# A change to a kernel

A Trainium2 kernel in Tile. Each change is traced through the code before it is run; then its result is given, and at the end why.

## The inputs

From the reference program:

~~~python
D_MODEL = 1024
BATCH = 1
SEQ = 1024
DEPTH = 2
CHUNK = 64
Q_BLOCK = 128
N_EVEN = (DEPTH + 1) // 2
N_ODD = DEPTH // 2
A_HEADS = 4
A_DK = 128
A_DV = 128
CONV_WIDTH = 4
B_HEADS = 4
B_DH = 128
IDX_HEADS = 8
IDX_DIM = 64
TOPK_MAX = 256
C_HEADS = 4
C_DH = 128
D_HEADS = 4
D_DK = 128
D_DV = 128
REL_BUCKETS = 32
REL_MAX_DIST = 128
D_FF = ((8 * D_MODEL // 3 + 255) // 256) * 256
A_QKV_W = 2 * A_HEADS * A_DK + A_HEADS * A_DV
B_W = B_HEADS * B_DH
EVEN_WIDTHS = (A_QKV_W, A_HEADS * A_DV, A_HEADS, A_HEADS, B_W, B_W, B_W, IDX_HEADS * IDX_DIM, IDX_DIM, IDX_HEADS)
EVEN_IN = A_QKV_W + A_HEADS * A_DV + 2 * A_HEADS + 3 * B_W + IDX_HEADS * IDX_DIM + IDX_DIM + IDX_HEADS
MIX_EVEN = A_HEADS * A_DV + B_HEADS * B_DH
C_W = C_HEADS * C_DH
ODD_WIDTHS = (C_W, C_W, C_W, D_HEADS * D_DK, D_HEADS * D_DK, D_HEADS * D_DV, D_HEADS * D_DV)
ODD_IN = 3 * C_W + 2 * D_HEADS * D_DK + 2 * D_HEADS * D_DV
MIX_ODD = C_HEADS * C_DH + D_HEADS * D_DV
def setup_inputs(seed: int = 0) -> dict:
    key = jax.random.key(seed)
    ks = jax.random.split(key, 16)
    f32 = jnp.float32
    def normal(k, shape, scale):
        return jax.random.normal(k, shape, f32) * scale
    x = normal(ks[0], (BATCH, SEQ, D_MODEL), 1.0)
    norm_g = 1.0 + normal(ks[1], (DEPTH, 4, D_MODEL), 0.02)
    w_in_even = normal(ks[2], (N_EVEN, D_MODEL, EVEN_IN), D_MODEL ** -0.5)
    conv_w_even = normal(ks[3], (N_EVEN, CONV_WIDTH, A_QKV_W), CONV_WIDTH ** -0.5)
    a_log_even = jnp.log(jax.random.uniform(ks[4], (N_EVEN, A_HEADS), f32, 1.0, 16.0))
    dt = jnp.exp(jax.random.uniform(ks[5], (N_EVEN, A_HEADS), f32, math.log(1e-3), math.log(1e-1)))
    dt_bias_even = dt + jnp.log(-jnp.expm1(-dt))
    a_norm_even = 1.0 + normal(ks[6], (N_EVEN, A_DV), 0.02)
    w_out_even = normal(ks[7], (N_EVEN, MIX_EVEN, D_MODEL), MIX_EVEN ** -0.5)
    rel_bias = normal(ks[8], (REL_BUCKETS, B_HEADS), 0.5)
    w_in_odd = normal(ks[9], (N_ODD, D_MODEL, ODD_IN), D_MODEL ** -0.5)
    lb_logits = normal(ks[10], (DEPTH, D_HEADS * D_DK), 0.1)
    d_norm_odd = 1.0 + normal(ks[11], (N_ODD, D_DV), 0.02)
    w_out_odd = normal(ks[12], (N_ODD, MIX_ODD, D_MODEL), MIX_ODD ** -0.5)
    w_gate = normal(ks[13], (DEPTH, D_MODEL, D_FF), D_MODEL ** -0.5)
    w_up = normal(ks[14], (DEPTH, D_MODEL, D_FF), D_MODEL ** -0.5)
    w_down = normal(ks[15], (DEPTH, D_FF, D_MODEL), D_FF ** -0.5)
    return {"x": x, "norm_g": norm_g, "w_in_even": w_in_even, "conv_w_even": conv_w_even,
            "a_log_even": a_log_even, "dt_bias_even": dt_bias_even, "a_norm_even": a_norm_even,
            "w_out_even": w_out_even, "rel_bias": rel_bias, "w_in_odd": w_in_odd,
            "lb_logits": lb_logits, "d_norm_odd": d_norm_odd, "w_out_odd": w_out_odd,
            "w_gate": w_gate, "w_up": w_up, "w_down": w_down}
def setup_inputs(seed=0):
    import zlib
    import numpy as np
    out = dict(_drawn_inputs(seed))
    spreads = {}
    factors = {'a_norm_even': 2.917, 'lb_logits': 8.0, 'd_norm_odd': 7.112}
    for name, (base, spread) in spreads.items():
        noise = np.random.default_rng([zlib.crc32(name.encode()), seed]).standard_normal(out[name].shape)
        drawn = base * np.exp(spread * noise) if base else spread * noise
        out[name] = __import__('jax').numpy.asarray(drawn.astype(out[name].dtype))
    for name, factor in factors.items():
        out[name] = (out[name] * factor).astype(out[name].dtype)
    return out
~~~

## The kernel

This version passes the check below. Parts that the changes do not touch are left out, as marked.

~~~python
import math
from collections import deque
from contextlib import ExitStack
from itertools import zip_longest
import numpy as np
import concourse.bass as bass
import concourse.tile as tile
from concourse import mybir
from concourse._compat import with_exitstack
F32 = mybir.dt.float32
F32R = mybir.dt.float32r
BF = mybir.dt.bfloat16
U32 = mybir.dt.uint32
AF = mybir.ActivationFunctionType
OP = mybir.AluOpType
AX = mybir.AxisListType.X
PSUM = bass.MemoryType.PSUM
DRAM = bass.MemoryType.DRAM
P = 128
S = 1024
D = 1024
HS = 512
NT = 4
KD = 8
DFF = 2816
NF = DFF // P
NH = 4
BIG = 1.0e30
FGROUPS = (4, 4, 4, 4, 4, 2)
ACT_BUFS = 8
PART_BUFS = 10
AHEAD = 100000
SKIP0 = 14
RATE1 = 1.5
U_QKV, U_KI, U_QI, U_QB, U_KB, U_VB, U_Z = 0, 12, 13, 17, 21, 25, 29
U_ODD = 33
U_QD, U_FD, U_ID, U_GD, U_QC, U_KC, U_VC = 33, 37, 41, 45, 49, 53, 57
U_OUT = 61
U_FFN = 77
FFN_STRIDE = 66
N_UNITS = U_FFN + 2 * FFN_STRIDE
C_ID, C_U, C_ONES = 0, 128, 256
C_COLS = 384
A_M = 0
A_M0T = 7 * 128
A_OH = 8 * 128
A_COLS = 8 * 128 + 384
A_MASKS = 8 * 128
D_M8 = 0
D_M4, D_M2, D_M1, D_MD = 128, 256, 384, 512
D_SCAN = 640
D_L = 1152
D_COLS = 1280
G_NG, G_CONV, G_LB, G_AB = 0, 64, 112, 120
G_COLS = 128
# ... lines 56 to 78 left out
    m8 = np.zeros((P, P), bool)
# ... lines 80 to 91 left out
class Trunk:
    def __init__(self, ctx, tc, ins, out, dbg=None):
# ... lines 94 to 97 left out
        pool = lambda name, bufs=1, **kw: ctx.enter_context(tc.tile_pool(name=name, bufs=bufs, **kw))
# ... lines 99 to 102 left out
        self.hp = pool("hp", 2)
# ... lines 104 to 106 left out
    def nm(self, s):
        self.n += 1
        return f"{s}_{self.n}"
    def t(self, pool, shape, tag, dt=F32, **kw):
        return pool.tile(shape, dt, tag=tag, name=self.nm(tag), **kw)
    def banks(self, **n):
        if self.ps is not None:
            self.ps.close()
        self.ps, self.shares = ExitStack(), n
        self.psum = self.ps.enter_context(self.tc.tile_pool(name=self.nm("ps"), bufs=1, space=PSUM))
    def mx(self, who):
        return self.t(self.psum, [P, 512], who, bufs=self.shares[who])
    def acc(self):
        return self.mx("acc")
# ... lines 121 to 126 left out
        self.ident, self.ut, self.ones = c(C_ID), c(C_U), c(C_ONES)
# ... lines 128 to 136 left out
        self.eps, self.lnscale, self.one = self.k[:, 1:2], self.k[:, 2:3], self.k[:, 3:4]
# ... lines 138 to 142 left out
        self.zs = two([HS, 512], "zs")
# ... lines 144 to 151 left out
    def first(self):
        return self.tc.high_priority(offset=AHEAD)
    def split(self, src, hi, lo, engines):
        nc = self.nc
        nc.scalar.activation(hi, src, AF.Copy)
        n = src.shape[-1] // len(engines)
        for i, e in enumerate(engines):
            c = slice(i * n, (i + 1) * n)
            i = e.tensor_tensor(out=lo[:, c], in0=src[:, c], in1=hi[:, c].bitcast(F32), op=OP.subtract)
            if e is nc.vector:
                self.last = i
        return hi, lo
    def behind(self, gen):
        with self.tc.issue_after(self.last.ins):
            return next(gen, self) is not self
    def pace(self):
        if self.slow is not None:
            self.due += self.rate
            while self.due >= 1.0 and self.slow is not None:
                self.due -= 1.0
                if not self.behind(self.slow):
                    self.slow = None
    def finish(self):
        while self.slow is not None:
            if not self.behind(self.slow):
                self.slow = None
    def spread(self, gen, rate):
        self.slow, self.rate, self.due = gen, rate, 0.0
    def sigmoid(self, dst, src):
        sc = self.nc.scalar
        sc.activation(dst, src, AF.Exp, scale=-1.0)
        sc.activation(dst, dst, AF.Ln, bias=self.one)
        sc.activation(dst, dst, AF.Exp, scale=-1.0)
    def silu(self, dst, src):
        nc = self.nc
        nc.vector.tensor_copy(dst, src)
        sig = self.t(self.hp, [P, HS + 3], "xp", bufs=1)[:, 0:HS]
        self.sigmoid(sig, dst)
        nc.vector.tensor_tensor(out=dst, in0=dst, in1=sig, op=OP.mult)
    def wload(self, u):
        nc = self.nc
        with self.first():
            raw = self.t(self.wp, [P, 1024], "wraw")
            nc.sync.dma_start(raw, self.ins["w_units"][u])
            hi, lo = (self.t(self.wp, [P, 1024], n, F32R) for n in ("whi", "wlo"))
            w = self.split(raw, hi, lo, (nc.gpsimd, nc.vector))
        self.pace()
        return w
    def mm3(self, out, l, r, start, stop):
        mm = self.nc.tensor.matmul
        mm(out, l[0], r[0], start=start, stop=False)
        mm(out, l[0], r[1], start=False, stop=False)
        mm(out, l[1], r[0], start=False, stop=stop)
    def dense_fm(self, u, y):
        w = self.wload(u)
        ps = self.acc()
        for k in range(KD):
            self.mm3(ps, [t[:, k * P:(k + 1) * P] for t in w], y[k], k == 0, k == KD - 1)
        return ps
    def dense_tm(self, u0, y):
        for t0 in range(0, NT, 2):
            ps = [self.acc() for _ in range(2)]
            for ui in range(4):
                w = self.wload(u0 + ui)
                for kk in range(2):
                    k = 2 * ui + kk
                    for i in range(2):
                        tt = t0 + i
                        self.mm3(ps[i], [t[:, tt * P:(tt + 1) * P] for t in y[k]],
                                 [t[:, kk * 512:(kk + 1) * 512] for t in w], k == 0, k == KD - 1)
            yield from enumerate(ps, t0)
    def rstd(self, pool, ss, n, width, tag):
        r = self.t(pool, [P, width], tag)
        self.nc.vector.tensor_scalar(r, ss, 1.0 / n, 1e-6, op0=OP.mult, op1=OP.add)
        o = self.t(pool, [P, width], tag + "o")
        self.nc.gpsimd.tensor_tensor(out=o, in0=r, in1=self.nhalf.broadcast_to([P, width]), op=OP.pow)
        return o
    def sumsq(self, acc, k, src):
        nc = self.nc
        if k == 0:
            acc = self.t(self.hp, [P, HS], "ssq")
            nc.scalar.activation(acc, src, AF.Square)
        else:
            sq = self.t(self.hp, [P, HS], "sq")
            nc.scalar.activation(sq, src, AF.Square)
            nc.vector.tensor_tensor(out=acc, in0=acc, in1=sq, op=OP.add)
        return acc
    def inv_rms(self, acc):
        nc = self.nc
        ps = self.acc()
        nc.tensor.matmul(ps, self.ones, acc, start=True, stop=True)
        r = self.t(self.hp, [P, HS], "rs", bufs=1)
        nc.scalar.activation(r, ps, AF.Ln, scale=1.0 / D, bias=self.eps)
        nc.scalar.activation(r, r, AF.Exp, scale=-0.5)
        return r
    def ng(self, l, i, k):
        c = G_NG + (l * 4 + i) * KD + k
        return self.gg[:, c:c + 1]
    def to_y(self, l, i, tiles, r):
        nc = self.nc
        y = []
        for k in range(KD):
            hi, lo = (self.t(self.yp, [P, HS], f"{n}{k}", F32R) for n in ("yhi", "ylo"))
            nc.vector.scalar_tensor_tensor(tiles[k], tiles[k], self.ng(l, i, k), r, op0=OP.mult, op1=OP.mult)
            nc.scalar.activation(hi, tiles[k], AF.Copy)
            e = nc.vector if k % 2 else nc.gpsimd
            e.tensor_tensor(out=lo, in0=tiles[k], in1=hi.bitcast(F32), op=OP.subtract)
            y.append((hi, lo))
        return y
    def part(self):
        if self.tail is not None:
            return self.t(self.tail, [P, HS], "tail")
        return self.t(self.ap, [P, HS], "part", bufs=PART_BUFS)
    def first_norm(self, half):
        with self.first():
            tiles, acc = [], None
            for k in range(KD):
                x = self.part()
                self.nc.sync.dma_start(x, self.ins["x"][k * P:(k + 1) * P, half * HS:(half + 1) * HS])
                acc = self.sumsq(acc, k, x)
                tiles.append(x)
            return self.to_y(0, 0, tiles, self.inv_rms(acc))
    def residual(self, l, i, src, dst, parts, acc, nxt, box):
        nc = self.nc
        with self.first():
            r = self.inv_rms(acc)
            acc = None
            for k in range(KD):
                p = parts[k]
                rows = slice(k * P, (k + 1) * P)
                h = self.t(self.hp, [P, HS], "hld")
                nc.sync.dma_start(h, src[rows])
                nc.vector.scalar_tensor_tensor(p, p, self.ng(l, i, k), r, op0=OP.mult, op1=OP.mult)
                nc.gpsimd.tensor_tensor(out=p, in0=p, in1=h, op=OP.add)
                nc.sync.dma_start(dst[rows], p)
                if nxt is not None:
                    acc = self.sumsq(acc, k, p)
        if nxt is not None:
            yield
            with self.first():
                r = self.inv_rms(acc)
            yield
            with self.first():
                box.append(self.to_y(*nxt, parts, r))
    def act(self, dt=F32):
        return self.t(self.ap, [P, HS], "act", dt, bufs=2 * ACT_BUFS)
    def outproj(self, l, half, box):
        nc = self.nc
        parts, cat, acc = [], [], None
        box.append(parts)
        with self.first():
            for k in range(KD):
                c = self.t(self.hp, [P, HS], "stage", bufs=2)
                nc.sync.dma_start(c, self.catT[l][k // 4][half][(k % 4) * P:(k % 4) * P + P])
                cat.append(self.split(c, self.act(F32R), self.act(F32R), (nc.vector,)))
# ... lines 307 to 366 left out
    def after_out(self, l, half, parts, box):
        cols = slice(half * HS, (half + 1) * HS)
        src = self.ins["x"][:, cols] if l == 0 else self.h[1][half]
        return self.residual(l, 1, src, self.h[2 * l][half], *parts, (l, 2), box)
    def after_ffn(self, l, half, parts, box):
        cols = slice(half * HS, (half + 1) * HS)
        dst = self.h[1][half] if l == 0 else self.out[:, cols]
        return self.residual(l, 3, self.h[2 * l][half], dst, *parts, (1, 0) if l == 0 else None, box)
    def fm_store(self, u, y, dst, r, func=AF.Copy, scale=1.0, dve=False):
        nc = self.nc
        ps = self.dense_fm(u, y)
        with self.first():
            s = self.t(self.hp, [P, HS], "stage", bufs=2)
            if dve:
                nc.vector.tensor_scalar(s, ps, scale, None, op0=OP.mult)
            elif func == AF.Silu:
                self.silu(s, ps)
            else:
                nc.scalar.activation(s, ps, func, scale=scale)
            nc.sync.dma_start(dst[r * P:(r + 1) * P], s)
    def tm_store(self, u0, y, dst, gain=None):
        nc = self.nc
        for tt, ps in self.dense_tm(u0, y):
            with self.first():
                s = self.t(self.hp, [P, HS], "stage", bufs=2)
                if gain is None:
                    nc.vector.tensor_copy(s, ps)
                else:
                    self.silu(s, ps)
                    s3 = s.rearrange("p (h d) -> p h d", h=NH)
                    nc.gpsimd.tensor_tensor(out=s3, in0=s3, in1=gain[:, None, :].broadcast_to([P, NH, P]), op=OP.mult)
                nc.sync.dma_start(dst[tt * P:(tt + 1) * P], s)
    def head_gain(self, pool, name):
        g = self.t(pool, [P, P], name)
        row = self.ins[name]
        self.nc.sync.dma_start(g, bass.AP(tensor=row.tensor, offset=row.offset, ap=[[0, P], [1, P]]))
        return g
# ... lines 404 to 410 left out
        ps = self.dense_fm(U_KI, y)
# ... lines 412 to 435 left out
        self.tm_store(U_Z, y, self.zs[half], gain=self.an)
    def proj_even_b(self, half, y):
        for r in range(4):
            self.fm_store(U_QI + r, y, self.qiT[half], r, dve=r % 2)
        for r in range(4):
            self.fm_store(U_QB + r, y, self.qbT[half], r, scale=P ** -0.5)
        for r in range(4):
            self.fm_store(U_KB + r, y, self.kbT[half], r, dve=True)
        self.tm_store(U_VB, y, self.vb[half])
    def proj_d(self, half, y):
        for r in range(4):
            self.fm_store(U_QD + r, y, self.qdT[half], r, func=AF.Silu)
        for r in range(4):
            self.fm_store(U_FD + r, y, self.fdT[half], r, dve=True)
        self.tm_store(U_ID, y, self.idv[half])
        self.tm_store(U_GD, y, self.gds[half], gain=self.dn)
    def proj_c(self, half, y):
        for r in range(4):
            self.fm_store(U_QC + r, y, self.qcT[half], r, scale=P ** -0.5)
        for r in range(4):
            self.fm_store(U_KC + r, y, self.kcT[half], r, dve=True)
        self.tm_store(U_VC, y, self.vc[half])
    def softplus(self, pool, dst, src, width, tag, scale=1.0):
        nc = self.nc
        a = self.t(pool, [P, width], tag)
        nc.scalar.activation(a, src, AF.Abs)
        nc.scalar.activation(a, a, AF.Exp, scale=-1.0)
        nc.scalar.activation(a, a, AF.Ln, bias=self.one)
        m = self.t(pool, [P, width], tag + "m")
        nc.vector.tensor_scalar(m, src, scale, 0.0, op0=OP.mult, op1=OP.max)
        nc.vector.tensor_tensor(out=dst, in0=m, in1=a, op=OP.add)
    def heads(self, t):
        return t.rearrange("p (h d) -> p h d", h=NH)
    def bc(self, col):
        return col[:, :, None].broadcast_to([P, NH, P])
    def deltanet_setup(self, pool):
        nc = self.nc
        am = self.t(pool, [P, A_MASKS], "sc")
        nc.sync.dma_start(am, self.ins["c_even"][:, 0:A_MASKS])
        self.am = self.t(pool, [P, A_MASKS], "am", BF)
        nc.vector.tensor_copy(self.am, am)
        self.state = None
        ab = self.gg[:, G_AB:G_AB + 8]
        self.nega = self.t(pool, [P, 4], "nega")
        nc.scalar.activation(self.nega, ab[:, 0:4], AF.Exp)
        nc.vector.tensor_scalar(self.nega, self.nega, -1.0, None, op0=OP.mult)
    def deltanet_gates(self, pool, half):
        nc = self.nc
        W = 16
# ... lines 485 to 491 left out
        g3 = g.rearrange("p (a b) -> p a b", b=4)
        nc.vector.tensor_tensor(out=g3, in0=g3, in1=self.nega[:, None, :].broadcast_to([P, 4, 4]), op=OP.mult)
        bz = self.t(pool, [P, 4, 4], "bz")
        nc.vector.tensor_copy(bz, ab[:, :, 4:8])
        beta = self.t(pool, [P, W], "beta")
        self.softplus(pool, beta, bz.rearrange("p a b -> p (a b)"), W, "gsp", scale=-1.0)
        nc.scalar.activation(beta, beta, AF.Exp, scale=-1.0)
        ps = self.mx("a")
        nc.tensor.matmul(ps[:, 0:W], self.ut, g, start=True, stop=True)
        gc = self.t(pool, [P, W], "gc")
        nc.vector.tensor_copy(gc, ps[:, 0:W])
        ps = self.mx("a")
        nc.tensor.matmul(ps[:, 0:W], self.ones, g, start=True, stop=True)
        gl = self.t(pool, [P, W], "gl")
        nc.vector.tensor_copy(gl, ps[:, 0:W])
        kds = self.t(pool, [P, W], "kds")
        nc.vector.tensor_tensor(out=kds, in0=gl, in1=gc, op=OP.subtract)
        nc.scalar.activation(kds, kds, AF.Exp)
        egl = self.t(pool, [P, W], "egl")
        nc.scalar.activation(egl, gl, AF.Exp)
        egc = self.t(pool, [P, W], "egc")
        nc.scalar.activation(egc, gc, AF.Exp)
        return dict(g=g, beta=beta, gc=gc, kds=kds, egl=egl, egc=egc)
    def deltanet_chunk(self, pool, half, ci, G, side):
        nc = self.nc
        v, sc, te, pe = nc.vector, nc.scalar, nc.tensor, nc.gpsimd
        col = lambda n: G[n][:, ci * 4:ci * 4 + 4]
        toks = slice(ci * P, (ci + 1) * P)
        T = lambda tag: self.act() if side else self.t(pool, [P, 512], tag)
        hd = self.heads
        mx = lambda: self.mx("b" if side else "a")
        qkv = []
        for i in range(3):
            x = hd(T(f"qkv{i}"))
            nc.sync.dma_start(x, self.qkvT[half][i * 512:(i + 1) * 512, toks].rearrange("(c p) t -> p c t", p=P))
            qkv.append(x)
        qn, kn, vT = qkv
        z = T("zt")
        nc.sync.dma_start(z, self.zs[half][toks])
        for i, (x, b) in enumerate(((qn, self.lnscale), (kn, None))):
            sq = T("sq")
            sc.activation(hd(sq), x, AF.Square)
            ps = mx()
            te.matmul(ps, self.ones, sq, start=True, stop=True)
            sc.activation(sq, ps, AF.Ln, bias=self.eps)
            sc.activation(sq, sq, AF.Exp, scale=-0.5, bias=b if b is not None else 0.0)
            self.last = v.tensor_tensor(out=x, in0=x, in1=hd(sq), op=OP.mult)
            yield
        gr = mx()
        gb = T("sq")
        pe.tensor_tensor(out=hd(gb), in0=self.ones[:, None, :].broadcast_to([P, NH, P]), in1=self.bc(col("g")), op=OP.mult)
        for h in range(NH):
            te.matmul(hd(gr)[:, h], hd(gb)[:, h], self.ut, start=True, stop=True)
        qd = T("qd")
        sc.activation(qd, gr, AF.Exp)
        dec = T("dec")
        self.last = v.tensor_tensor(out=hd(dec), in0=hd(gr), in1=self.bc(col("gc")), op=OP.subtract)
        yield
        pe.affine_select(hd(dec), hd(dec), [[0, NH], [1, P]], OP.is_ge, -BIG, base=0, channel_multiplier=-1)
        sc.activation(dec, dec, AF.Exp)
        pe.tensor_tensor(out=hd(qd), in0=hd(qd), in1=qn, op=OP.mult)
        nt = T("nt")
        pe.tensor_tensor(out=hd(nt), in0=hd(dec), in1=self.bc(col("beta")), op=OP.mult)
        kk = mx()
        for h in range(NH):
            te.matmul(hd(kk)[:, h], kn[:, h], kn[:, h], start=True, stop=True)
        v.tensor_tensor(out=nt, in0=kk, in1=nt, op=OP.mult)
        kq = mx()
        for h in range(NH):
            te.matmul(hd(kq)[:, h], kn[:, h], qn[:, h], start=True, stop=True)
        self.last = v.tensor_tensor(out=dec, in0=kq, in1=dec, op=OP.mult)
        yield
        qk = dec
        mask = lambda o: self.am[:, o:o + P][:, None, :].broadcast_to([P, NH, P])
        idb = self.ident[:, None, :].broadcast_to([P, NH, P])
        tt_ = T("tt")
        pe.tensor_tensor(out=hd(tt_), in0=hd(nt), in1=mask(A_M0T), op=OP.mult)
        pe.tensor_tensor(out=hd(tt_), in0=idb, in1=hd(tt_), op=OP.subtract)
        ps = mx()
        for h in range(NH):
            te.transpose(hd(ps)[:, h], hd(tt_)[:, h], self.ident)
        tn = T("tn")
        sc.activation(tn, ps, AF.Copy)
        y = T("y")
        for l in range(1, 6):
            ps = mx()
            for h in range(NH):
                te.matmul(hd(ps)[:, h], hd(nt)[:, h], hd(tn)[:, h], start=True, stop=True)
            self.last = v.tensor_tensor(out=hd(y), in0=hd(ps), in1=mask(A_M + l * P), op=OP.mult)
            yield
            ps = mx()
            for h in range(NH):
                te.matmul(hd(ps)[:, h], hd(y)[:, h], hd(tt_)[:, h], start=True, stop=True)
            self.last = v.tensor_tensor(out=tt_, in0=tt_, in1=ps, op=OP.subtract)
            yield
            w = P if l < 5 else 64
            ps = mx()
            for h in range(NH):
                te.transpose(hd(ps)[0:w, h, 0:w], hd(tt_)[0:w, h, 0:w], self.ident[0:w, 0:w])
            sc.activation(hd(tn)[0:w, :, 0:w], hd(ps)[0:w, :, 0:w], AF.Copy)
        ps = mx()
        for h in range(NH):
            te.matmul(hd(ps)[64:, h, 0:64], hd(nt)[0:64, h, 64:], hd(tn)[0:64, h, 0:64], start=True, stop=True)
        sc.activation(hd(y)[64:, :, 0:64], hd(ps)[64:, :, 0:64], AF.Copy)
        ps = mx()
        for h in range(NH):
            te.matmul(hd(ps)[0:64, h, 64:], hd(y)[64:, h, 0:64], hd(tt_)[64:, h, 64:], start=True, stop=True)
        up = hd(tt_)[0:64, :, 64:]
        self.last = v.tensor_tensor(out=up, in0=up, in1=hd(ps)[0:64, :, 64:], op=OP.subtract)
        yield
        ps = mx()
        for h in range(NH):
            te.transpose(hd(ps)[:, h], kn[:, h], self.ident)
        ke, kd = T("ke"), T("kd")
        v.tensor_tensor(out=hd(ke), in0=hd(ps), in1=self.bc(col("egc")), op=OP.mult)
        self.last = v.tensor_tensor(out=hd(kd), in0=hd(ps), in1=self.bc(col("kds")), op=OP.mult)
        yield
        ps = mx()
        for h in range(NH):
            te.transpose(hd(ps)[:, h], vT[:, h], self.ident)
        vt = T("nt")
        sc.activation(vt, ps, AF.Copy)
        ps = mx()
        for h in range(NH):
            te.matmul(hd(ps)[:, h], hd(ke)[:, h], hd(tt_)[:, h], start=True, stop=True)
        wT = ke
        sc.activation(wT, ps, AF.Copy, scale=-1.0)
        st = self.state
        ps = mx()
        for h in range(NH):
            te.matmul(hd(ps)[:, h], hd(tt_)[:, h], hd(vt)[:, h], start=True, stop=st is None)
            if st is not None:
                te.matmul(hd(ps)[:, h], hd(wT)[:, h], hd(st)[:, h], start=False, stop=True)
        vn = T("y")
        v.tensor_tensor(out=hd(vn), in0=hd(ps), in1=self.bc(col("beta")), op=OP.mult)
        po = mx()
        for h in range(NH):
            if st is not None:
                te.matmul(hd(po)[:, h], hd(qd)[:, h], hd(st)[:, h], start=True, stop=False)
            te.matmul(hd(po)[:, h], hd(qk)[:, h], hd(vn)[:, h], start=st is None, stop=True)
        if half * 4 + ci < 7:
            ps = mx()
            for h in range(NH):
                te.matmul(hd(ps)[:, h], hd(kd)[:, h], hd(vn)[:, h], start=True, stop=True)
            ns = self.t(pool, [P, 512], "state", bufs=2)
            if st is None:
                v.tensor_copy(ns, ps)
            else:
                for h in range(NH):
                    v.scalar_tensor_tensor(hd(ns)[:, h], hd(st)[:, h], col("egl")[:, h:h + 1], hd(ps)[:, h],
                                           op0=OP.mult, op1=OP.add)
            self.state = ns
        self.gated_out(T, mx, pool, po, z, self.catT[0][0][half], toks)
    def gated_out(self, T, mx, pool, po, z, dst, toks):
        nc = self.nc
        hd = self.heads
        o = T("sq")
        nc.scalar.activation(o, po, AF.Square)
        ss = self.t(pool, [P, 4], "oss")
        nc.vector.tensor_reduce(ss, hd(o), axis=AX, op=OP.add)
        r = self.rstd(pool, ss, P, 4, "ors")
        nc.gpsimd.tensor_tensor(out=hd(z), in0=hd(z), in1=self.bc(r), op=OP.mult)
        nc.vector.tensor_tensor(out=o, in0=po, in1=z, op=OP.mult)
        self.store_T(T("sq"), mx(), o, dst, toks)
    def store_T(self, oT, ps, o, dst, toks):
        nc = self.nc
        hd = self.heads
        for h in range(NH):
            nc.tensor.transpose(hd(ps)[:, h], hd(o)[:, h], self.ident)
        nc.scalar.activation(oT, ps, AF.Copy)
        nc.sync.dma_start(dst[:, toks].rearrange("(h p) t -> p h t", p=P), hd(oT))
    def dsa_setup(self, pool):
        nc = self.nc
        rb = self.t(pool, [32, NH], "rb")
        nc.sync.dma_start(rb, self.ins["rel_bias"])
        rbb = self.t(pool, [P, 512], "pt", bufs=2)[0:32, 0:P]
        oh = self.t(pool, [P, 1024], "lg")[0:32, 0:384]
        nc.sync.dma_start(oh, self.ins["c_even"][0:32, A_OH:A_OH + 384])
        for h in range(NH):
            nc.vector.tensor_copy(rbb, rb[:, h:h + 1].broadcast_to([32, P]))
            ps = self.mx("w")
            nc.tensor.matmul(ps[:, 0:384], rbb, oh, start=True, stop=True)
            bb = self.t(pool, [P, 1024], "sc")
            nc.vector.tensor_copy(bb[:, 0:384], ps[:, 0:384])
            nc.sync.dma_start(self.bvec[h], bb[:, 0:384])
        self.pen0 = self.t(pool, [P, 256], "pen0", BF)
        nc.vector.memset(self.pen0, 0.0)
        nc.vector.memset(self.pen0[0:64, 192:256], -BIG)
    def key_cols(self, dst, src, L, start=0):
        if start < HS:
            n0 = min(L, HS)
            self.nc.sync.dma_start(dst[:, start:n0], src[0][:, start:n0])
        if L > HS:
            self.nc.sync.dma_start(dst[:, HS:L], src[1][:, 0:L - HS])
    def key_rows(self, dst, src, h, L):
        n0 = min(L, HS)
        cols = slice(h * P, (h + 1) * P)
        r = lambda s, n: s[0:n, cols].rearrange("(b p) d -> p b d", p=P)
        self.nc.sync.dma_start(dst[:, 0:n0 // P, :], r(src[0], n0))
        if L > HS:
            self.nc.sync.dma_start(dst[:, 4:L // P, :], r(src[1], L - HS))
    def dsa_select(self, pool, t):
        nc = self.nc
        v, sc, te, pe = nc.vector, nc.scalar, nc.tensor, nc.gpsimd
        half, ti = divmod(t, 4)
        L = (t + 1) * P
        toks = slice(ti * P, (ti + 1) * P)
        pieces = [(o, min(512, L - o)) for o in range(0, L, 512)]
        rl = lambda: self.t(pool, [P, 512], "rl")
        if t in (2, 4):
            if t == 2:
                self.kih = self.t(pool, [P, 1024], "kih", F32R)
                self.kil = self.t(pool, [64, 1024], "kil", F32R)
            cs = slice(half * HS, half * HS + HS)
            ki = rl()
            for p0 in (0, 64):
                nc.sync.dma_start(ki[p0:p0 + 64], self.kiT[half])
            sc.activation(self.kih[:, cs], ki, AF.Copy)
            pe.tensor_tensor(out=self.kil[:, cs], in0=ki[0:64], in1=self.kih[0:64, cs].bitcast(F32), op=OP.subtract)
        kih = self.kih
        qs = self.t(pool, [P, 8 * P], "qi", F32R)
        src = self.qiT[half][:, toks].rearrange("(c p) t -> p c t", p=64)
        for i in range(2):
            qi = rl()
            for p0 in (0, 64):
                nc.sync.dma_start(self.heads(qi[p0:p0 + 64]), src[:, 4 * i:4 * i + 4])
            q = qs[:, i * 512:i * 512 + 512]
            sc.activation(q, qi, AF.Copy)
            pe.tensor_tensor(out=q[64:], in0=qi[64:], in1=q[64:].bitcast(F32), op=OP.subtract)
        wi = self.t(pool, [P, 8], "wi")
        v.tensor_scalar(wi, self.ab[:, t, 8:16], 8 ** -0.5, None, op0=OP.mult)
        s = self.t(pool, [P, 1024], "sc")
        for (o, n) in pieces:
            for h in range(8):
                ps = self.mx("w")
                qh = slice(h * P, (h + 1) * P)
                te.matmul(ps[:, :n], qs[:, qh], kih[:, o:o + n], start=True, stop=False)
                te.matmul(ps[:, :n], qs[0:64, qh], self.kil[:, o:o + n], start=False, stop=True)
                r = rl()
                sc.activation(r[:, :n], ps[:, :n], AF.Relu, scale=0.125)
                w = wi[:, h:h + 1]
                if h == 0:
                    v.tensor_scalar(s[:, o:o + n], r[:, :n], w, None, op0=OP.mult)
                else:
                    v.scalar_tensor_tensor(s[:, o:o + n], r[:, :n], w, s[:, o:o + n], op0=OP.mult, op1=OP.add)
                if h % 4 == 3:
                    yield
        v.memset(s[0:64, L - 64:L], -BIG)
        m8 = self.t(pool, [P, 8], "m8")
        for r in range(32):
            v.max(m8, s[:, :L])
            v.match_replace(s[:, :L], m8, s[:, :L], -3.0e38)
            if r % 2:
                yield
        self.pen = self.t(pool, [P, 1024], "pen", BF)
        v.tensor_scalar(self.pen[:, :L], s[:, :L], -2.0e38, -BIG, op0=OP.is_gt, op1=OP.mult)
        yield
    def dsa_attend(self, pool, t):
        nc = self.nc
        v, sc, te, pe = nc.vector, nc.scalar, nc.tensor, nc.gpsimd
        half, ti = divmod(t, 4)
        L = (t + 1) * P
        toks = slice(ti * P, (ti + 1) * P)
        pieces = [(o, min(512, L - o)) for o in range(0, L, 512)]
        pen = self.pen if t >= 2 else None
        qb = self.t(pool, [P, 4, P], "qb")
        nc.sync.dma_start(qb, self.qbT[half][:, toks].rearrange("(c p) t -> p c t", p=P))
        out = self.t(pool, [P, 512], "ob")
        sums = self.t(pool, [P, 4], "sums")
        near = min(L, 256)
        for h in range(NH):
            kT = self.t(pool, [P, 1024], "kT")
            self.key_cols(kT, [s_[h * P:(h + 1) * P] for s_ in self.kbT], L)
            vv = self.t(pool, [P, 8, P], "vv")
            self.key_rows(vv, self.vb, h, L)
            bp = self.t(pool, [P, 256], "bp", bufs=2)
            bv = self.bvec[h]
            nc.sync.dma_start(bp, bass.AP(tensor=bv.tensor, offset=bv.offset + 127, ap=[[383, P], [1, 256]]))
            pn = pen[:, L - near:L] if pen is not None else self.pen0[:, 256 - near:256]
            pe.tensor_tensor(out=bp[:, 256 - near:256], in0=bp[:, 256 - near:256], in1=pn, op=OP.add)
            lg = self.t(pool, [P, 1024], "lg")
            mxs = self.t(pool, [P, 4], "mxs")
            nm = 0
            for (o, n) in pieces:
                ps = self.mx("w")
                te.matmul(ps[:, :n], qb[:, h, :], kT[:, o:o + n], start=True, stop=True)
                far = max(0, min(n, L - near - o))
                for (a, b) in ((0, far), (far, n)):
                    if a == b:
                        continue
                    add = pen[:, o + a:o + b] if b <= far else bp[:, o + a - (L - 256):o + b - (L - 256)]
                    v.tensor_tensor_reduce(lg[:, o + a:o + b], ps[:, a:b], add, scale=1.0, scalar=-3.0e38,
                                           op0=OP.add, op1=OP.max, accum_out=mxs[:, nm:nm + 1])
                    nm += 1
            mneg = self.t(pool, [P, 1], "mneg")
            v.tensor_reduce(mneg, mxs[:, :nm], axis=AX, op=OP.max)
            v.tensor_scalar(mneg, mneg, -1.0, None, op0=OP.mult)
            sc.activation(lg[:, :L], lg[:, :L], AF.Exp, bias=mneg, accum_out=sums[:, h:h + 1])
            v.reciprocal(sums[:, h:h + 1], sums[:, h:h + 1])
            nb = L // P
            pts = []
            for b0 in range(0, nb, 4):
                nbb = min(4, nb - b0)
                ps = self.mx("w")
                for b in range(nbb):
                    te.transpose(ps[:, b * P:(b + 1) * P], lg[:, (b0 + b) * P:(b0 + b + 1) * P], self.ident)
                pt = self.t(pool, [P, 512], "pt", bufs=2)
                sc.activation(pt[:, :nbb * P], ps[:, :nbb * P], AF.Copy)
                pts += [pt[:, b * P:(b + 1) * P] for b in range(nbb)]
            po = self.mx("w")[:, 0:P]
            for b in range(nb):
                te.matmul(po, pts[b], vv[:, b, :], start=b == 0, stop=b == nb - 1)
            v.tensor_scalar(self.heads(out)[:, h], po, sums[:, h:h + 1], None, op0=OP.mult)
            yield
        self.store_T(self.t(pool, [P, 512], "pt", bufs=2), self.mx("w"), out, self.catT[0][1][half], toks)
    def stick(self, pool, half, h):
        nc = self.nc
        v, sc, te, pe = nc.vector, nc.scalar, nc.tensor, nc.gpsimd
        L = (half + 1) * HS
        q = self.t(pool, [P, HS], "qc")
        nc.sync.dma_start(q, self.qcT[half][h * P:(h + 1) * P])
        kT = self.t(pool, [P, 1024], "kc")
        self.key_cols(kT, [s_[h * P:(h + 1) * P] for s_ in self.kcT], L)
        vv = self.t(pool, [P, 8, P], "vc_")
# ... lines 816 to 819 left out
        nb = L // P
# ... lines 821 to 858 left out
        v, sc = nc.vector, nc.scalar
# ... lines 860 to 895 left out
    def hgrn_chunk(self, pool, half, ci):
        nc = self.nc
        v, sc, te, pe = nc.vector, nc.scalar, nc.tensor, nc.gpsimd
        hd = self.heads
        toks = slice(ci * P, (ci + 1) * P)
        T = lambda tag, **kw: self.t(pool, [P, 512], tag, **kw)
# ... lines 902 to 911 left out
        sc.activation(sp, sp, AF.Exp, scale=-1.0)
        sc.activation(sp, sp, AF.Ln, bias=self.one)
# ... lines 914 to 924 left out
        sc.activation(e, e, AF.Exp, scale=-1.0)
        sc.activation(e, e, AF.Ln, bias=self.one)
# ... lines 927 to 937 left out
        egl = self.t(pool, [P, NH, 1], "degl")
        v.tensor_copy(egl, hd(qg)[:, :, P - 1:P])
        pe.tensor_tensor(out=qg, in0=qg, in1=q, op=OP.mult)
        kd = T("kd")
# ... lines 942 to 977 left out
        ps = self.mx("a")
# ... lines 979 to 982 left out
        ps = self.mx("a")
# ... lines 984 to 987 left out
        st = self.dstate
# ... lines 989 to 993 left out
        if half * 4 + ci < 7:
# ... lines 995 to 998 left out
            if st is None:
                v.tensor_copy(ns, ps)
            else:
                for h in range(NH):
                    v.scalar_tensor_tensor(hd(ns)[:, h], hd(st)[:, h], egl[:, h], hd(ps)[:, h], op0=OP.mult, op1=OP.add)
            self.dstate = ns
        self.gated_out(T, lambda: self.mx("a"), pool, po, z, self.catT[1][1][half], toks)
    def dump(self, name, src):
        if self.dbg is not None and name in self.dbg:
            self.nc.sync.dma_start(self.dbg[name], src)
    def since(self, mark):
        return self.tc.high_priority(offset=self.tc.cur_priority - mark)
    def deltanet(self, pool, half):
        G = self.deltanet_gates(pool, half)
        for ci in range(4):
            yield from self.deltanet_chunk(pool, half, ci, G, False)
    def deltanet_pairs(self, pool, half):
        G = self.deltanet_gates(pool, half)
        for ci in (0, 2):
            for _ in zip_longest(*(self.deltanet_chunk(pool, half, ci + i, G, i == 1) for i in range(2))):
                yield
    def dsa(self, pool, half):
        ahead = deque([self.dsa_attend(pool, 0), self.dsa_attend(pool, 1)] if half == 0 else [])
        for t in range(2 if half == 0 else 4, half * 4 + 4):
            for n, _ in enumerate(self.dsa_select(pool, t)):
                if n % 3 == 2 and ahead and next(ahead[0], self) is self:
                    ahead.popleft()
                if n >= 16:
                    while ahead:
                        deque(ahead.popleft(), maxlen=0)
                yield
            ahead.append(self.dsa_attend(pool, t))
        yield from ahead[0]
    def run(self):
        tc = self.tc
        every = lambda gen: deque(gen, maxlen=0)
        self.dn = self.head_gain(self.cp, "d_norm")
        self.banks(acc=2, a=2, b=2, w=2)
        m0 = ExitStack()
        pool = m0.enter_context(tc.tile_pool(name="m0", bufs=1))
# ... lines 1039 to 1042 left out
        with self.since(mark):
            self.deltanet_setup(pool)
            self.dsa_setup(pool)
            b = self.dsa(pool, 0)
            for n, _ in enumerate(self.deltanet_pairs(pool, 0)):
                if n >= SKIP0:
                    for _ in range(2):
# ... lines 1050 to 1066 left out
        pool = m1.enter_context(tc.tile_pool(name="m1", bufs=1))
# ... lines 1068 to 1097 left out
        for _ in range(len(FGROUPS) - 1):
# ... lines 1099 to 1101 left out
        self.tail = m1.enter_context(tc.tile_pool(name="m2", bufs=KD))
# ... lines 1103 to 1122 left out
def trunk_kernel(ctx: ExitStack, tc: tile.TileContext, ins, out, dbg=None):
    Trunk(ctx, tc, ins, out, dbg).run()
# ... lines 1125 to 1129 left out
    def fm(w, c0, u):
        units[u] = w[:, c0:c0 + P].reshape(KD, P, P).transpose(1, 0, 2).reshape(P, 1024)
    def tm(w, c0, u):
        for i in range(w.shape[0] // 256):
            units[u + i] = w[i * 256:(i + 1) * 256, c0:c0 + 512].reshape(2, P, 512).transpose(1, 0, 2).reshape(P, 1024)
# ... lines 1135 to 1184 left out
def kernel(**inputs):
    import concourse.bacc as bacc
    from concourse.bass_utils import run_bass_kernel_spmd
    nc = bacc.Bacc("TRN2", target_bir_lowering=False, num_devices=1)
    arrays = lay_out(**inputs)
    ins = {k: nc.dram_tensor(f"in_{k}_dram", v.shape, mybir.dt.from_np(v.dtype), kind="ExternalInput").ap()
           for k, v in arrays.items()}
    out = nc.dram_tensor("out_0_dram", (D, S), F32, kind="ExternalOutput").ap()
    with tile.TileContext(nc, schedule_with_timeline_sim=True) as tc:
        trunk_kernel(tc, ins, out)
    r = run_bass_kernel_spmd(nc, [{f"in_{k}_dram": v for k, v in arrays.items()}], core_ids=[0])
    return np.ascontiguousarray(r.results[0]["out_0_dram"].T).reshape(1, S, D)
~~~

## The check

Each version is built for the chip and then run in the instruction-level simulator with its race detector on. The run must end, and the outputs must be finite and agree with the reference within bounds. A version can fail by a data race, a semaphore race, a deadlock, NaN or inf, wrong values, a read of memory that it has not written, or a refusal by the build. The simulator fills memory that was never written with NaN and refuses most reads of bytes that still belong to an earlier tile. Tile gives a tile its slot at its first write; tiles of one tag take their slots in the order in which the code first writes them, while other ready work may be reordered; a deadlock over slots is found when the kernel is built. The race detector takes semaphore waits and drains, with what follows from them, as order. Queue order serves between TensorE's matmuls and transposes, except in the row-tile case below; on another engine it does not order a compute instruction's write after an earlier compute instruction's read, whatever the distance. It also counts as data races, when nothing orders them, two engines on one PSUM bank and 32-partition quadrant, reads included; two matmuls from different row tiles of one tiling mode into one bank and quadrant; and two Pool instructions in which different Q7 cores both read or both write the same 16 partitions, the cores being counted from each operand's start partition. A wait on an engine's compute instruction covers its earlier compute instructions. Most reads of SBUF or PSUM bytes last written under another tensor's name are refused, padding included.

## Change 1, to the kernel above

~~~diff
--- before.py
+++ after.py
@@ -31,6 +31,7 @@
 PART_BUFS = 10
 AHEAD = 100000
 SKIP0 = 14
+PEN_BUFS = 2
 RATE1 = 1.5
 U_QKV, U_KI, U_QI, U_QB, U_KB, U_VB, U_Z = 0, 12, 13, 17, 21, 25, 29
 U_ODD = 33
@@ -279,7 +280,7 @@
             for k in range(KD):
                 p = parts[k]
                 rows = slice(k * P, (k + 1) * P)
-                h = self.t(self.hp, [P, HS], "hld")
+                h = self.t(self.hp, [P, HS], "hld", bufs=3)
                 nc.sync.dma_start(h, src[rows])
                 nc.vector.scalar_tensor_tensor(p, p, self.ng(l, i, k), r, op0=OP.mult, op1=OP.mult)
                 nc.gpsimd.tensor_tensor(out=p, in0=p, in1=h, op=OP.add)
@@ -509,9 +510,10 @@
         nc.scalar.activation(kds, kds, AF.Exp)
         egl = self.t(pool, [P, W], "egl")
         nc.scalar.activation(egl, gl, AF.Exp)
-        egc = self.t(pool, [P, W], "egc")
-        nc.scalar.activation(egc, gc, AF.Exp)
-        return dict(g=g, beta=beta, gc=gc, kds=kds, egl=egl, egc=egc)
+        negc = self.t(pool, [P, W], "egc")
+        nc.scalar.activation(negc, gc, AF.Exp)
+        nc.vector.tensor_scalar(negc, negc, -1.0, None, op0=OP.mult)
+        return dict(g=g, beta=beta, gc=gc, kds=kds, egl=egl, negc=negc)
     def deltanet_chunk(self, pool, half, ci, G, side):
         nc = self.nc
         v, sc, te, pe = nc.vector, nc.scalar, nc.tensor, nc.gpsimd
@@ -526,20 +528,9 @@
             nc.sync.dma_start(x, self.qkvT[half][i * 512:(i + 1) * 512, toks].rearrange("(c p) t -> p c t", p=P))
             qkv.append(x)
         qn, kn, vT = qkv
-        z = T("zt")
-        nc.sync.dma_start(z, self.zs[half][toks])
-        for i, (x, b) in enumerate(((qn, self.lnscale), (kn, None))):
-            sq = T("sq")
-            sc.activation(hd(sq), x, AF.Square)
-            ps = mx()
-            te.matmul(ps, self.ones, sq, start=True, stop=True)
-            sc.activation(sq, ps, AF.Ln, bias=self.eps)
-            sc.activation(sq, sq, AF.Exp, scale=-0.5, bias=b if b is not None else 0.0)
-            self.last = v.tensor_tensor(out=x, in0=x, in1=hd(sq), op=OP.mult)
-            yield
+        gb = T("nt")
+        pe.tensor_tensor(out=hd(gb), in0=self.ones[:, None, :].broadcast_to([P, NH, P]), in1=self.bc(col("g")), op=OP.mult)
         gr = mx()
-        gb = T("sq")
-        pe.tensor_tensor(out=hd(gb), in0=self.ones[:, None, :].broadcast_to([P, NH, P]), in1=self.bc(col("g")), op=OP.mult)
         for h in range(NH):
             te.matmul(hd(gr)[:, h], hd(gb)[:, h], self.ut, start=True, stop=True)
         qd = T("qd")
@@ -547,20 +538,40 @@
         dec = T("dec")
         self.last = v.tensor_tensor(out=hd(dec), in0=hd(gr), in1=self.bc(col("gc")), op=OP.subtract)
         yield
+        for x, tag, b in ((kn, "sq", 0.0), (qn, "y", self.lnscale)):
+            sq = T(tag)
+            sc.activation(hd(sq), x, AF.Square)
+            ps = mx()
+            te.matmul(ps, self.ones, sq, start=True, stop=True)
+            sc.activation(sq, ps, AF.Ln, bias=self.eps)
+            sc.activation(sq, sq, AF.Exp, scale=-0.5, bias=b)
+            self.last = v.tensor_tensor(out=x, in0=x, in1=hd(sq), op=OP.mult)
+            yield
         pe.affine_select(hd(dec), hd(dec), [[0, NH], [1, P]], OP.is_ge, -BIG, base=0, channel_multiplier=-1)
         sc.activation(dec, dec, AF.Exp)
-        pe.tensor_tensor(out=hd(qd), in0=hd(qd), in1=qn, op=OP.mult)
         nt = T("nt")
         pe.tensor_tensor(out=hd(nt), in0=hd(dec), in1=self.bc(col("beta")), op=OP.mult)
         kk = mx()
         for h in range(NH):
             te.matmul(hd(kk)[:, h], kn[:, h], kn[:, h], start=True, stop=True)
         v.tensor_tensor(out=nt, in0=kk, in1=nt, op=OP.mult)
+        pe.tensor_tensor(out=hd(qd), in0=hd(qd), in1=qn, op=OP.mult)
         kq = mx()
         for h in range(NH):
             te.matmul(hd(kq)[:, h], kn[:, h], qn[:, h], start=True, stop=True)
         self.last = v.tensor_tensor(out=dec, in0=kq, in1=dec, op=OP.mult)
         yield
+        ps = mx()
+        for h in range(NH):
+            te.transpose(hd(ps)[:, h], kn[:, h], self.ident)
+        kd = T("kd")
+        self.last = v.tensor_tensor(out=hd(kd), in0=hd(ps), in1=self.bc(col("kds")), op=OP.mult)
+        yield
+        ps = mx()
+        for h in range(NH):
+            te.transpose(hd(ps)[:, h], vT[:, h], self.ident)
+        vt = vT
+        sc.activation(vt, hd(ps), AF.Copy)
         qk = dec
         mask = lambda o: self.am[:, o:o + P][:, None, :].broadcast_to([P, NH, P])
         idb = self.ident[:, None, :].broadcast_to([P, NH, P])
@@ -592,6 +603,8 @@
         ps = mx()
         for h in range(NH):
             te.matmul(hd(ps)[64:, h, 0:64], hd(nt)[0:64, h, 64:], hd(tn)[0:64, h, 0:64], start=True, stop=True)
+        z = T("nt")
+        nc.sync.dma_start(z, self.zs[half][toks])
         sc.activation(hd(y)[64:, :, 0:64], hd(ps)[64:, :, 0:64], AF.Copy)
         ps = mx()
         for h in range(NH):
@@ -599,29 +612,17 @@
         up = hd(tt_)[0:64, :, 64:]
         self.last = v.tensor_tensor(out=up, in0=up, in1=hd(ps)[0:64, :, 64:], op=OP.subtract)
         yield
+        st = self.state
+        if st is not None:
+            ps = mx()
+            for h in range(NH):
+                te.matmul(hd(ps)[:, h], kn[:, h], hd(st)[:, h], start=True, stop=True)
+            for h in range(NH):
+                v.scalar_tensor_tensor(vt[:, h], hd(ps)[:, h], col("negc")[:, h:h + 1], vt[:, h],
+                                       op0=OP.mult, op1=OP.add)
         ps = mx()
         for h in range(NH):
-            te.transpose(hd(ps)[:, h], kn[:, h], self.ident)
-        ke, kd = T("ke"), T("kd")
-        v.tensor_tensor(out=hd(ke), in0=hd(ps), in1=self.bc(col("egc")), op=OP.mult)
-        self.last = v.tensor_tensor(out=hd(kd), in0=hd(ps), in1=self.bc(col("kds")), op=OP.mult)
-        yield
-        ps = mx()
-        for h in range(NH):
-            te.transpose(hd(ps)[:, h], vT[:, h], self.ident)
-        vt = T("nt")
-        sc.activation(vt, ps, AF.Copy)
-        ps = mx()
-        for h in range(NH):
-            te.matmul(hd(ps)[:, h], hd(ke)[:, h], hd(tt_)[:, h], start=True, stop=True)
-        wT = ke
-        sc.activation(wT, ps, AF.Copy, scale=-1.0)
-        st = self.state
-        ps = mx()
-        for h in range(NH):
-            te.matmul(hd(ps)[:, h], hd(tt_)[:, h], hd(vt)[:, h], start=True, stop=st is None)
-            if st is not None:
-                te.matmul(hd(ps)[:, h], hd(wT)[:, h], hd(st)[:, h], start=False, stop=True)
+            te.matmul(hd(ps)[:, h], hd(tt_)[:, h], vt[:, h], start=True, stop=True)
         vn = T("y")
         v.tensor_tensor(out=hd(vn), in0=hd(ps), in1=self.bc(col("beta")), op=OP.mult)
         po = mx()
@@ -674,6 +675,7 @@
             bb = self.t(pool, [P, 1024], "sc")
             nc.vector.tensor_copy(bb[:, 0:384], ps[:, 0:384])
             nc.sync.dma_start(self.bvec[h], bb[:, 0:384])
+        self.pen = {}
         self.pen0 = self.t(pool, [P, 256], "pen0", BF)
         nc.vector.memset(self.pen0, 0.0)
         nc.vector.memset(self.pen0[0:64, 192:256], -BIG)
@@ -720,7 +722,7 @@
             pe.tensor_tensor(out=q[64:], in0=qi[64:], in1=q[64:].bitcast(F32), op=OP.subtract)
         wi = self.t(pool, [P, 8], "wi")
         v.tensor_scalar(wi, self.ab[:, t, 8:16], 8 ** -0.5, None, op0=OP.mult)
-        s = self.t(pool, [P, 1024], "sc")
+        s = self.act() if t == 3 else self.t(pool, [P, 1024], "sc")
         for (o, n) in pieces:
             for h in range(8):
                 ps = self.mx("w")
@@ -737,14 +739,53 @@
                 if h % 4 == 3:
                     yield
         v.memset(s[0:64, L - 64:L], -BIG)
-        m8 = self.t(pool, [P, 8], "m8")
-        for r in range(32):
-            v.max(m8, s[:, :L])
-            v.match_replace(s[:, :L], m8, s[:, :L], -3.0e38)
-            if r % 2:
-                yield
-        self.pen = self.t(pool, [P, 1024], "pen", BF)
-        v.tensor_scalar(self.pen[:, :L], s[:, :L], -2.0e38, -BIG, op0=OP.is_gt, op1=OP.mult)
+        yield from self.best(pool, t, s, L)
+    def best(self, pool, t, s, L):
+        nc = self.nc
+        v, sc = nc.vector, nc.scalar
+        K = 256
+        s = s[:, :L]
+        pen = self.t(pool, [P, 1024], "pen", BF, bufs=PEN_BUFS)[:, :L]
+        k = self.t(pool, [P, 16], "tk", bufs=2)
+        c = lambda i: k[:, i:i + 1]
+        n, sg, th, gk, nb, nc1, nc2, rej, g, cut, need = map(c, range(11))
+        sc.activation(pen, s, AF.Sign, accum_out=n)
+        v.tensor_scalar(sg, n, 2.0 * K - L, 2.0, op0=OP.is_ge, op1=OP.mult)
+        v.tensor_scalar(sg, sg, -1.0, None, op0=OP.add)
+        v.tensor_scalar(th, sg, 2.0 * K - L - 0.5, 0.5, op0=OP.mult, op1=OP.add)
+        v.tensor_scalar(gk, sg, K - (L + 1) / 2, (L + 1) / 2, op0=OP.mult, op1=OP.add)
+        v.memset(nb, -2.0)
+        yield
+        for b in range(30, -1, -1):
+            sc.activation(pen, s, AF.Sign, scale=sg, bias=nb, accum_out=n)
+            v.tensor_scalar(rej.bitcast(U32), n, th, float(1 << b), op0=OP.is_lt, op1=OP.mult)
+            u = nb.bitcast(U32)
+            if b:
+                v.scalar_tensor_tensor(u, u, 1 << (b - 1), rej.bitcast(U32), op0=OP.bitwise_or, op1=OP.bitwise_xor)
+            else:
+                v.tensor_tensor(out=u, in0=u, in1=rej.bitcast(U32), op=OP.bitwise_xor)
+            yield
+        v.scalar_tensor_tensor(nc1, nb, -2.0 ** -126, nb, op0=OP.is_le, op1=OP.mult)
+        v.tensor_scalar(g, nc1, -1.0, None, op0=OP.mult)
+        v.scalar_tensor_tensor(pen, s, sg, g.broadcast_to([P, L]), op0=OP.mult, op1=OP.is_gt, accum_out=n)
+        v.scalar_tensor_tensor(nc2, nc1, 2.0 ** -24 + 2.0 ** -30, nc1, op0=OP.mult, op1=OP.add)
+        v.tensor_tensor(out=nc2, in0=nc2, in1=nc1, op=OP.subtract)
+        v.tensor_scalar(g, n, gk, None, op0=OP.is_ge)
+        v.scalar_tensor_tensor(nc1, nc2, g, nc1, op0=OP.mult, op1=OP.add)
+        v.tensor_scalar(cut, nc1, sg, -1.0, op0=OP.mult, op1=OP.mult)
+        yield
+        v.tensor_scalar(pen, s, cut, None, op0=OP.is_gt, op1=OP.add, accum_out=n)
+        v.tensor_scalar(need, n, -1.0 * K, None, op0=OP.add)
+        rank = self.t(pool, [P, 512], "pt", bufs=2).bitcast(BF)[:, :L]
+        eq = pen
+        v.tensor_scalar(eq, s, cut, None, op0=OP.is_equal)
+        yield
+        v.tensor_tensor_scan(rank, self.one.broadcast_to([P, L]), eq, need, op0=OP.mult, op1=OP.add)
+        v.scalar_tensor_tensor(eq, rank, 0.0, eq, op0=OP.is_le, op1=OP.mult)
+        yield
+        v.scalar_tensor_tensor(pen, s, cut, eq, op0=OP.is_le, op1=OP.subtract)
+        v.tensor_scalar(pen, pen, -BIG, None, op0=OP.mult)
+        self.pen[t] = pen
         yield
     def dsa_attend(self, pool, t):
         nc = self.nc
@@ -753,7 +794,7 @@
         L = (t + 1) * P
         toks = slice(ti * P, (ti + 1) * P)
         pieces = [(o, min(512, L - o)) for o in range(0, L, 512)]
-        pen = self.pen if t >= 2 else None
+        pen = self.pen.get(t)
         qb = self.t(pool, [P, 4, P], "qb")
         nc.sync.dma_start(qb, self.qbT[half][:, toks].rearrange("(c p) t -> p c t", p=P))
         out = self.t(pool, [P, 512], "ob")
@@ -1019,16 +1060,14 @@
                 yield
     def dsa(self, pool, half):
         ahead = deque([self.dsa_attend(pool, 0), self.dsa_attend(pool, 1)] if half == 0 else [])
-        for t in range(2 if half == 0 else 4, half * 4 + 4):
-            for n, _ in enumerate(self.dsa_select(pool, t)):
+        for ts in ((2, 3),) if half == 0 else ((4,), (5,), (6,), (7,)):
+            for n, _ in enumerate(zip_longest(*(self.dsa_select(pool, t) for t in ts))):
                 if n % 3 == 2 and ahead and next(ahead[0], self) is self:
                     ahead.popleft()
-                if n >= 16:
-                    while ahead:
-                        deque(ahead.popleft(), maxlen=0)
                 yield
-            ahead.append(self.dsa_attend(pool, t))
-        yield from ahead[0]
+            ahead += [self.dsa_attend(pool, t) for t in ts]
+        for g in ahead:
+            yield from g
     def run(self):
         tc = self.tc
         every = lambda gen: deque(gen, maxlen=0)
~~~

### Trace

1. Hunks in order.
 - `PEN_BUFS = 2` is new.
 - `hld` goes from two slots to three in `hp`.
 - In the gates, `egc` becomes `negc`, same tag `"egc"`, negated on Vector.
 - In `deltanet_chunk`, `gb` moves to tag `nt`. The norm loop moves behind `dec` and uses tags `sq` and `y`. The `qd` product moves down, and `kd` and `vt` move up, with `vt` stored in place over `vT`. `z` moves to tag `nt`. Tags `ke` and `zt` vanish. The state term becomes `kn`·`st`, folded into `vt`.
 - In `dsa_setup`, `self.pen = {}`.
 - In `dsa_select`, `s` comes from `act` at t = 3, and the 32 max rounds give way to `best`, which uses tags `pen` (2), `tk` (2) and `pt` (2).
 - `dsa_attend` reads `self.pen.get(t)`.
 - `dsa` zips the selects of t = 2 and t = 3 in half 0, while half 1 runs them singly.

2. `hld`: each h is DMA-written, then read by the Pool add. A third slot costs 2 KiB. `zt` and `ke` give back 4 KiB in m0, while the second `pen` takes 2 KiB. Growth is small and the full total cannot be formed.

3. `negc`: is the sign carried once? Formerly `ke = egc*K`, `wT = -(ke^T tt)`, and the product was tt^T V − tt^T(egc·K·S). Now `ps = kn^T st`, then `vt = ps*negc + vt = V − egc·K·S`, then `tt_^T vt`. The results are equal. For the first chunk `st is None`, and the block is skipped. `in0` is PSUM and `in1` is SBUF, so only one PSUM tensor is read. Each new matmul is a start/stop group of its own, so a later head clearing bits in the bank changes no data.

4. Tag `nt`, one slot on the non-side chunk. `gb` is last read by the four `gr` matmuls; `nt` is first written after that, by the Pool product with `beta`. `nt` is last read by `te.matmul(hd(ps)[64:, h, 0:64], hd(nt)[0:64, h, 64:], ...)`, which stands just above `z = T("nt")`. No read of an old tile follows a newer tile's first write in the code. Tag `y`: the `qn` square is finished before loop l = 1 writes `y`, and `vn` comes after the last `y` matmul. Tag `sq`: the `kn` square ends before `o`. These close.

5. `vt = vT`: the transposes read `vT` into PSUM and the activation writes back over the same tile. That is a write after a read on one tile, which Tile orders with a semaphore. `hd(ps)` and `vt` are both [128,4,128].

6. Does the paired chunk read the right state? Yields per chunk: 1 (dec), 2 (norms), 1 (kq), 1 (kd), 10 (loop), 1 (up), which makes 16. The old count is 2+1+1+10+1+1 = 16. `st = self.state` stands after the last yield, and chunk ci runs to its end, setting `self.state = ns`, before chunk ci+1 resumes. The read is of the right tile.

7. `s = self.act() if t == 3`: L = 512 and the tile is [128,512], so it fits. A side chunk has at most about ten `act` tiles live at once (kn, vt, qd, dec, nt, kd, tt, tn, y, z), and one more stays within 16.

8. Now the zip. `for ts in ((2, 3),)` steps select(2), then select(3), in turn. In m0, `bufs=1`, the tags `qi`, `wi` and `rl` name no `bufs` of their own, so each has one slot. `w` has two banks from `self.banks(acc=2, a=2, b=2, w=2)`.
 Trip 0 of t = 2 (L = 384, one piece):
 - It makes `qs2` in `qi`, `wi2`, and `s2` in `sc`.
 - Heads 0 to 3 run: w tiles 1–4, rl tiles.
 - `if h % 4 == 3: yield` stops at h = 3. Heads 4 to 7 have yet to read `qs2` and `wi2`.
 Trip 0 of t = 3:
 - `qs = self.t(pool, [P, 8 * P], "qi", F32R)` is `qs3`.
 - `qi = rl()` is filled by DMA, and then `sc.activation(q, qi, AF.Copy)` is the first write of `qs3`.
 - Its heads 0 to 3 write w tiles 5–8.
 Trip 1 of t = 2:
 - Head 4 takes w tile 9 and executes `te.matmul(ps[:, :n], qs[:, qh], ...)` from `qs2`.

9. Who waits for whom?
 - The first write of `qs3` needs the only `qi` slot. That slot is freed after the last reader of `qs2`, the head 7 matmul of t = 2.
 - That matmul writes w tile 12, and head 4 writes w tile 9. Tiles of one tag are first written in code order, so tile 9 must follow tile 5.
 - Tile 5 is written by t = 3's head 0 matmul, which reads `qs3`.
 So `qs3` waits for `qs2`'s release, the release waits for tile 9, tile 9 waits for tile 5, and tile 5 waits for `qs3`. The cycle is closed.

10. Is there a way round through another slot? The single `rl` slot gives a second cycle. t = 3's `qi = rl()` holds it until `sc.activation(q, qi, ...)` can write `qs3`, while t = 2's head 4 needs `r = rl()`, later in the same tag. With `r` blocked, heads 4 and 5 fill both w banks and head 6 has none, so `qs2` is never released. `wi` is a third: `wi3` waits for t = 2's heads 4 to 7 on Vector, whose `r` tiles come behind t = 3's. Reordering of ready work does not help, since no link in the cycle is ready.

11. Was this in the kernel before? There, one select ran at a time beside an attend, and attend uses `qb`, `kT`, `vv`, `lg`, `ob` and `pt`, none of them a one-slot tag of select. The old interleave held no such cycle. The zip is what creates it.

12. The remaining places, briefly. `best` at b = 30: `nb = -2.0` has bits 0xC0000000. `(u | 1<<29) ^ rej` drops bit 30 if rejected and tries bit 29, and b = 0 only clears. The trial threshold is sound. `rank` is bf16 over 1024 columns in a 2 KiB `pt` tile, and only its sign near zero is used, from `need` ≥ −256 upward in whole numbers. `pen`, `tk` and `pt` each have two slots for two selects; `rank` is freed by Vector work that needs no `pt`. `self.pen.get(t)` gives None for t = 0 and 1, and attend(2) and attend(3) are appended after both selects end. No operand there is seen to break an engine rule.

13. The call of `dsa` in `run` is printed (`b = self.dsa(pool, 0)`), and the stepping below it is left out. However it is stepped, select(2) and select(3) alternate inside the generator, so the cycle does not rest on unseen lines.

14. Weighing: the arithmetic of the deltanet rewrite and the threshold search appears sound. The slot cycle over `qi`, `rl` and `w` is certain on every schedule that follows code order within a tag, and it would be met when the kernel is built, before any value is computed. A build refusal over an operand form in `best` is a lesser possibility. The forecast is a deadlock.

Verdict before the run: it deadlocks (chance of passing: 8 in 100).

### Result

The version deadlocked.

~~~text
DeadlockException: Deadlock detected!
Tile hld_1334_6365 (needed by I-6366, InstDMACopy from kernel.py::284) is waiting for a slot of tag 'hld' of pool 'hp' (bufs=3); all of that tag's slots are held by hld_1328_6342, hld_1330_6349, hld_1332_6357.
Tile bp_519_2422 (needed by I-2423, InstDMACopy from kernel.py::810) is waiting for a slot of tag 'bp' of pool 'm0' (bufs=2); all of that tag's slots are held by bp_454_2186, bp_501_2352.
Tile qb_563_2638 (needed by I-2639, InstDMACopy from kernel.py::799) is waiting for a slot of tag 'qb' of pool 'm0' (bufs=1); all of that tag's slots are held by qb_449_2178.
Tile kT_499_2348 (needed by I-2349, InstDMACopy from kernel.py::685) is waiting for a slot of tag 'kT' of pool 'm0' (bufs=1); all of that tag's slots are held by kT_452_2182.
Tile wi_411_2045 (needed by I-2046, InstTensorScalarPtr from kernel.py::724) is waiting for a slot of tag 'wi' of pool 'm0' (bufs=1); all of that tag's slots are held by wi_398_2007.
Tile rl_410_2040 (needed by I-2041, InstDMACopy from kernel.py::719) is waiting for a slot of tag 'rl' of pool 'm0' (bufs=1); all of that tag's slots are held by rl_409_2035.
Tile qi_408_2034 (needed by I-2038, InstActivation from kernel.py::721) is waiting for a slot of tag 'qi' of pool 'm0' (bufs=1); all of that tag's slots are held by qi_395_1996.
Tile vv_500_2350 (needed by I-2351, InstDMACopy from kernel.py::692) is waiting for a slot of tag 'vv' of pool 'm0' (bufs=1); all of that tag's slots are held by vv_453_2184.
Tile gspm_1004_4915 (needed by I-4916, InstTensorScalarPtr from kernel.py::466) is waiting for a slot of tag 'gspm' of pool 'm0' (bufs=1); all of that tag's slots are held by gspm_1000_4904.
Tile gsp_1003_4911 (needed by I-4912, InstActivation from kernel.py::462) is waiting for a slot of tag 'gsp' of pool 'm0' (bufs=1); all of that tag's slots are held by gsp_999_4900.
[cut]
~~~

## Trying a fix

Steps 8 to 10 found this fault: `qi_408` waits for `qi_395`, `wi_411` for `wi_398`, and `rl_410` for `rl_409`. The list is cut. A repair must emit heads 4 to 7 of t = 2 before t = 3 starts; that needs no space.

~~~diff
--- before.py
+++ after.py
@@ -701,4 +701,6 @@
         pieces = [(o, min(512, L - o)) for o in range(0, L, 512)]
         rl = lambda: self.t(pool, [P, 512], "rl")
+        if t == 3:
+            yield
         if t in (2, 4):
             if t == 2:
~~~

With one empty trip, t = 2 emits head 7 before t = 3 makes `qs`, so every reader of the old `qi`, `wi` and `rl` tiles stands earlier in code. The zip grows from 38 trips to 39, 37 of them still shared, and no tile is added. The 13 attend steps cover the ten that attends 0 and 1 need. The remaining risk is a fault in `best` or an `act` wait that the deadlock hid. Chance of passing: 77 in 100.

The patched version passed the check.

The run confirms that one empty trip cures the cycle, for the check alone, as the patched version was not run on a chip. It adds no tile and no sync: select(3) starts one trip later, so one shared trip of the zip is given up. The run also shows that the space and the `act` slots suffice. `best` was not tested alone. The singly run selects of half 1 need no mending. The try's "must" is too strong: by the same reading a second slot for `qi` and for `wi` would also break the cycle where the space allows, since t = 3 could then write `qs3` and `wi3` while those of t = 2 are still to be read. That was not run.

## Why change 1 failed

Two rules decide the case. A slot is free only after the last use of its old tile, and tiles of one tag are first written in code order. The second comes from the check's statement; the first is how Tile releases a slot. Before the change `dsa` ran one select to its end before the next began, so every reader of `qs`, `wi` and the `rl` tiles stood in the code ahead of the next select's first write.

On a chip. The build stops while the instructions are being ordered, so no program exists and nothing reaches a chip.

On a chip. The build stops while the instructions are being ordered, so no program exists and nothing reaches a chip.

The trace in hindsight. The forecast was right, and step 9 decided it.

Step 10 has the right `rl` cycle but one false detail: "heads 4 and 5 fill both w banks". By step 9's own numbering those heads write w tiles 9 and 10, behind the unwritten tiles 5 to 8, so they get no bank.

Step 11's list of what attend uses leaves out `pen`, which was a one-slot tag of select in the old kernel. The old drain at `n >= 16` emitted its readers before the next select wrote `pen`, so the step's conclusion holds.

Step 6 recounts to 16 yields, old and new. The patched version keeps the `best` and deltanet code and leaves `s` of t = 3 in `act`. Its pass settles for the check what steps 2, 7 and 12 left open, the room in `act` included. Step 13 names the left-out stepping in `run` and does not depend on it.

To carry over. When two generators that share tags are interleaved, list the tiles still to be read at each yield. Where the other generator's next tile has to take the slot of one of them, check that none of the remaining reads waits in turn, through the order or the slots of another tag, for work that needs that next tile. An offset past the last such read is one way out, and a further slot can be another.
